# A change to a kernel

A Trainium2 kernel in raw Bass. Each change is traced through the code before it is run; then its result is given, and at the end why.

## The inputs

From the reference program:

~~~python
D_MODEL = 1024
BATCH = 1
SEQ = 1024
DEPTH = 1
DEC_BATCH = 8
DEC_SEQ = 1
PAST_LEN = 8192
PAGE_SIZE = 128
MIX_WIDTH = D_MODEL
HGRN_WIDTH = MIX_WIDTH // 2
HGRN_HEADS = 4
HGRN_DK = HGRN_WIDTH // HGRN_HEADS
HGRN_DV = HGRN_WIDTH // HGRN_HEADS
HGRN_CHUNK = 64
POOL_WIDTH = MIX_WIDTH - HGRN_WIDTH
POOL_WINDOWS = (2, 4, 8, 16)
POOL_GROUPS = len(POOL_WINDOWS)
POOL_GROUP_DIM = POOL_WIDTH // POOL_GROUPS
POOL_STATE = max(POOL_WINDOWS) - 1
IN_PROJ = 4 * HGRN_WIDTH + POOL_WIDTH
MEM_LEN = 256
X_HEADS = 4
X_HEAD_DIM = D_MODEL // X_HEADS
D_FF = -(-8 * D_MODEL // (3 * 256)) * 256
EPS = 1e-6
kernel_name = "hgrn2_pool_hybrid_decode_step"
_drawn_inputs = setup_inputs
def setup_inputs(seed: int = 0) -> dict:
    key = jax.random.key(seed)
    ks = jax.random.split(key, 24)
    f32 = jnp.float32
    nrm = lambda k, s, sc: jax.random.normal(k, s, f32) * sc
    gain = lambda k, s: 1.0 + 0.02 * jax.random.normal(k, s, f32)
    return {
        "x_prompt": nrm(ks[0], (BATCH, SEQ, D_MODEL), 1.0),
        "x_sample": nrm(ks[1], (DEC_BATCH, DEC_SEQ, D_MODEL), 1.0),
        "mem_prompt": nrm(ks[2], (BATCH, MEM_LEN, D_MODEL), 1.0),
        "state_hgrn": nrm(ks[3], (DEPTH, DEC_BATCH, HGRN_HEADS, HGRN_DK, HGRN_DV), 0.3),
        "state_pool": nrm(ks[4], (DEPTH, DEC_BATCH, POOL_STATE, POOL_WIDTH), 1.0),
        "cache_mem_k": nrm(ks[5], (DEPTH, DEC_BATCH, MEM_LEN, X_HEADS, X_HEAD_DIM), 1.0),
        "cache_mem_v": nrm(ks[6], (DEPTH, DEC_BATCH, MEM_LEN, X_HEADS, X_HEAD_DIM), 1.0),
        "g_mix": gain(ks[7], (DEPTH, D_MODEL)),
        "w_in": nrm(ks[8], (DEPTH, D_MODEL, IN_PROJ), D_MODEL ** -0.5),
        "hgrn_lb": nrm(ks[9], (DEPTH + 1, HGRN_WIDTH), 0.1),
        "hgrn_norm": gain(ks[10], (DEPTH, HGRN_WIDTH)),
        "pool_mix": nrm(ks[11], (DEPTH, POOL_GROUPS, POOL_GROUP_DIM, POOL_GROUP_DIM), POOL_GROUP_DIM ** -0.5),
        "pool_scale": gain(ks[12], (DEPTH, POOL_WIDTH)),
        "w_out": nrm(ks[13], (DEPTH, MIX_WIDTH, D_MODEL), MIX_WIDTH ** -0.5),
        "g_mem": gain(ks[14], (DEPTH, D_MODEL)),
        "w_mem_kv": nrm(ks[15], (DEPTH, D_MODEL, 2 * D_MODEL), D_MODEL ** -0.5),
        "g_cross": gain(ks[16], (DEPTH, D_MODEL)),
        "w_cq": nrm(ks[17], (DEPTH, D_MODEL, D_MODEL), D_MODEL ** -0.5),
        "w_co": nrm(ks[18], (DEPTH, D_MODEL, D_MODEL), D_MODEL ** -0.5),
        "g_ffn": gain(ks[19], (DEPTH, D_MODEL)),
        "w_ffn_in": nrm(ks[20], (DEPTH, D_MODEL, 2 * D_FF), D_MODEL ** -0.5),
        "w_ffn_out": nrm(ks[21], (DEPTH, D_FF, D_MODEL), D_FF ** -0.5),
        "g_final": gain(ks[22], (D_MODEL,)),
    }
def setup_inputs(seed=0):
    import zlib
    import numpy as np
    out = dict(_drawn_inputs(seed))
    spreads = {}
    factors = {'hgrn_norm': 8.0,
     'pool_scale': 5.286,
     'g_mem': 2.876,
     'g_cross': 8.0,
     'g_ffn': 4.561,
     'g_final': 2.816}
    for name, (base, spread) in spreads.items():
        noise = np.random.default_rng([zlib.crc32(name.encode()), seed]).standard_normal(out[name].shape)
        drawn = base * np.exp(spread * noise) if base else spread * noise
        out[name] = __import__('jax').numpy.asarray(drawn.astype(out[name].dtype))
    for name, factor in factors.items():
        out[name] = (out[name] * factor).astype(out[name].dtype)
    return out
~~~

## The kernel

This version passes the check below. Parts that the changes do not touch are left out, as marked.

~~~python
from contextlib import ExitStack
import numpy as np
import concourse.bass as bass
from concourse import mybir
from concourse.alu_op_type import AluOpType as ALU
ACT = mybir.ActivationFunctionType
F32 = mybir.dt.float32
F32R = mybir.dt.float32r
I32 = mybir.dt.int32
AX_X = mybir.AxisListType.X
P = 128
D = 1024
KB = D // P
TP = 1024
NS = 8
T = TP + NS
CH = 344
NC = T // CH
H = 4
W = 512
# ... lines 21 to 24 left out
PAST = 15
M = 256
XD = 256
# ... lines 28 to 49 left out
    n, done, scaled = 0, 4, 0
    for p in ph:
        p.first, p.done, p.scaled = n, done, scaled
# ... lines 53 to 56 left out
def hybrid_layer(nc, t):
# ... lines 58 to 60 left out
    after = {a.name: b for a, b in zip(phases, phases[1:])}
    after["in0"] = None
    TAIL = ph[f"in{FB - 1}"]
    with ExitStack() as ctx:
        def sem(name):
            return ctx.enter_context(nc.semaphore(name))
        base = 16512
        spot = [base]
        def put(name, shape, dt=F32, at=None):
            free = int(np.prod(shape[1:])) * 4
            off = spot[0] if at is None else at
            if at is None:
                spot[0] += (free + 31) // 32 * 32
            assert off + free <= 229344, (name, off + free)
            return nc.alloc_sbuf_tensor_at(name, list(shape), dt, offset=off)
# ... lines 76 to 82 left out
        ident = put("ident", [P, P])
# ... lines 84 to 89 left out
        gmem = put("gmem", [P, KB])
# ... lines 91 to 99 left out
        comb = put("comb", [P, 32])
# ... lines 101 to 104 left out
        Z = T * 4
# ... lines 106 to 122 left out
        pa = put("pa", [P, TP], at=r0 + 14 * Z)
        pb = put("pb", [P, TP], at=r0 + 15 * Z)
        utok = put("utok", [32, W], at=r0 + 13 * Z)
# ... lines 126 to 130 left out
        r2 = r0 + 16 * Z
        sqacc = put("sqacc", [P, T], at=r2)
        xnew = put("xnew", [P, 2, CH], at=r2 + Z)
        xsq = put("xsq", [P, 2, CH], at=r2 + Z + 2 * CH * 4)
        qT = put("qT", [P, KB, T], at=r0)
        o_lo = put("o_lo", [P, KB, T], F32R, at=r0)
        o_hi = put("o_hi", [P, KB, T], F32R, at=r0 + 8 * Z)
        g2 = r0 + 8 * Z
# ... lines 139 to 147 stand in the diff
        qs = put("qs", [P, KB, P], at=r2 + 24576)
        pr = put("pr", [P, H, XD], at=r2 + 24576 + 4096)
        prT = put("prT", [P, KB, P], at=r2 + 24576 + 8192)
        smax = put("smax", [P, H], at=r2 + 24576 + 13312)
        nmax = put("nmax", [P, H], at=r2 + 24576 + 13312 + 32)
        den = put("den", [P, H], at=r2 + 24576 + 13312 + 64)
        rden = put("rden", [P, H], at=r2 + 24576 + 13312 + 96)
        kc = [put(f"kc{n}", [P, D], at=g2 + 24576 + n * 4096) for n in range(2)]
        v_at = (r2 + 38400, r2 + 8192)
        vc = [[put(f"vc{g}{s}", [P, D], at=v_at[g] + s * 4096) for s in range(2)] for g in range(2)]
        raw_b = put("raw_b", [P, 2, KB, P], at=r2 + 16384)
        raw_v = put("raw_v", [P, 2, KB, P], at=r2 + 8192)
        keys = [vc[0], kc]
        ssc = put("ssc", [P, 2, NS * H], at=r2 + 38016)
        sst = put("sst", [32, 8], at=r2 + 38272)
# ... lines 163 to 169 stand in the diff
        s_lo = put("s_lo", [P, KB, T], F32R, at=r0)
        s_hi = put("s_hi", [P, KB, T], F32R, at=r0 + 8 * Z)
        acc = put("acc", [P, KB, T], at=r2)
# ... lines 173 to 179 left out
        xsq2 = put("xsq2", [P, 2, CH], at=r2 + Z)
        raw7 = [put("raw_c", [P, 2, KB, P], at=g2), raw]
        wh7 = [w_hi[n // 2][:, KP * (n % 2):KP * (n % 2 + 1), :] for n in range(4)]
        wl7 = [w_lo[n // 2][:, KP * (n % 2):KP * (n % 2 + 1), :] for n in range(4)]
        for n in range(3):
            wh7.append(put(f"wh7_{n}", [P, KP, P], F32R, at=g2 + 8192 + n * 4096)[:, :, :])
# ... lines 186 to 208 left out
        pm = ctx.enter_context(nc.psum_tensor("pm", [P, 8, 512], F32))
        bank = [pm[:, b, :] for b in range(8)]
        def wide(b0, n=2):
            return pm[:, b0:b0 + n, :].rearrange("p b c -> p (b c)")
# ... lines 213 to 218 left out
        evac = sem("evac")
# ... lines 220 to 234 left out
        rb_made = sem("rb_made")
# ... lines 236 to 248 left out
        turned = sem("turned")
# ... lines 250 to 285 left out
        sq_made = sem("sq_made")
        sq_added = sem("sq_added")
# ... lines 288 to 294 stand in the diff
        kv_turned = sem("kv_turned")
        kv_nat = sem("kv_nat")
        kn_out = sem("kn_out")
# ... lines 298 to 333 left out
        so_out = sem("so_out")
# ... lines 335 to 432 left out
        def _(sp):
            def load_stripe(p, i, s, wait=True):
# ... lines 435 to 441 left out
                src = v[:, :, bass.ds(i * step + (off + extra), P)]
                if p.name == "kv":
                    dst, arrived, _ = raw_slot(p, i, s)
                    sp.dma_start(dst, src).then_inc(arrived, 16)
                else:
                    sp.dma_start(raw[:, s, 0:kb, :], src).then_inc(raw_in[s], 16)
# ... lines 448 to 454 left out
            for n in range(9):
                t0, rows = y_block(n)
# ... lines 457 to 460 left out
            sp.dma_start(xt[8][own:rows, :], t["x_sample"].rearrange("b o d -> (b o) d")).then_inc(xt_in[2], 16)
# ... lines 462 to 534 left out
            for p in phases:
# ... lines 536 to 558 left out
                if p.name == "gu":
                    for n in range(p.stripes):
# ... lines 561 to 566 left out
                        if n == 6:
                            sp.wait_ge(utok_made, 4)
                            sp.dma_start(t["pool_prompt"][0], utok[0:PAST, :]).then_inc(stored, 16)
                            sp.dma_start(t["pool_sample"][:, PAST - 1, :], utok[PAST:PAST + NS, :]).then_inc(stored, 16)
                            sp.dma_start(t["pool_sample"][:, 0:PAST - 1, :], t["state_pool"][:, 1:PAST, :]).then_inc(stored, 16)
# ... lines 572 to 576 left out
                    sp.wait_ge(S0_made, PAIRS + 1)
                    sp.dma_start(t["hgrn_prompt"][0].rearrange("h k v -> k h v"), hg["S0"][:, :, :]).then_inc(stored, 16)
                if p.name == "cq":
# ... lines 580 to 585 stand in the diff
                        sp.wait_ge(ssc_made, 2 * b + s - 2)
                    sp.dma_start(keys[b % 2][s][:, :],
                                 k_rows[b * M + s * P:b * M + (s + 1) * P, :]).then_inc(kc_in[b % 2][s], 16)
                def load_values(n, s):
                    v_rows = t["cache_mem_v"].rearrange("b m h d -> (b m) (h d)")
# ... lines 591 to 597 stand in the diff
                                 v_rows[n * M + s * P:n * M + (s + 1) * P, :]).then_inc(vc_in[n % 2][s], 16)
                if p.name == "cq":
                    for s in range(2):
# ... lines 601 to 605 left out
                if p.name == "kv":
                    sp.wait_ge(mem_step, 6)
# ... lines 608 to 631 left out
                elif p.name != "kv":
                    with sp.Fori(at, p.stripes // 2) as i:
# ... lines 634 to 646 stand in the diff
                            load_values(n, s)
            for n, (c, k1) in enumerate(Y_SENT):
                k0 = Y_SENT[n - 1][1] + 1 if n and Y_SENT[n - 1][0] == c else 0
                part_of_y = (slice(None), slice(k0, k1 + 1), slice(c * CH, (c + 1) * CH))
                sp.wait_ge(y_made, n + 1)
                sp.dma_start(t["y_cols"][part_of_y], acc[part_of_y]).then_inc(y_out[c], 16)
# ... lines 653 to 655 left out
            sp.wait_ge(kn_out, 16)
# ... lines 657 to 672 left out
        def _(pool):
            pool.memset(ident[:, :], 0.0).then_inc(setup, 1)
# ... lines 675 to 690 left out
            pool.tensor_tensor(sel[:, :], ident[0:64, 0:NS], ident[0:64, 32:32 + NS], ALU.add).then_inc(sel_made, 1)
# ... lines 692 to 702 left out
            def v_copy(i, s):
                p_ = 2 * i + s
                pool.wait_ge(evac, ph["gu"].done)
                pool.wait_ge(turned, p_ + 1)
# ... lines 707 to 713 left out
            def sample_v():
                pool.memset(vdup[:, :, :], 0.0).then_inc(vd_made, 1)
                pool.memset(qz[:, :, :, :], 0.0).then_inc(qz_made, 1)
                pool.wait_ge(evac, ph["qfi"].done + 8 * NC)
                pool.wait_ge(vd_made, 1)
                pool.tensor_copy(vdup[:, :, 0:NS], i_[:, :, TP:T])
                pool.tensor_copy(vdup[:, :, 32:32 + NS], i_[:, :, TP:T]).then_inc(vd_made, 1)
            steps = [0]
            def pooling(g):
# ... lines 723 to 731 left out
                pool.wait_ge(evac, ph["gu"].done + NC * (g + 1))
# ... lines 733 to 758 left out
            def final_squares():
                pool.wait_ge(fprod, 3 * NC)
                pool.memset(sqfin[:, :], 0.0).then_inc(fsq_added, 1)
                def one(i, s, c, e, slot):
                    a = acc[:, bass.ds(2 * i + s, 1), c * CH:(c + 1) * CH].squeeze(1)
                    pool.wait_ge(evac, p.done + e + 1)
# ... lines 765 to 787 left out
            def sample_values():
                pool.wait_ge(evac, p.done)
# ... lines 790 to 852 left out
            for p in phases:
                if p.name == "out":
                    mixer_end()
                if p.name in ("out", "co"):
                    pool.wait_ge(evac, p.done + 1)
# ... lines 858 to 906 left out
        def _(act):
            def split_hi(p, i, s, free):
                src, arrived, count = raw_slot(p, i, s) if p.name == "kv" else raw_slot(p, 0, s)
# ... lines 910 to 914 left out
                act.activation(w_hi[s][:, :, :], src, ACT.Copy).then_inc(hi_made, 1)
# ... lines 916 to 926 left out
            def x_square(n):
                rows = y_block(n)[1]
# ... lines 929 to 931 left out
                act.activation(junk[0:rows, :], xt[n][0:rows, :], ACT.Square, accum_out=ss[0:rows, n:n + 1]).then_inc(x_sq, 1)
            def x_round(n):
                c, (k0, k1) = n // 3, PARTS[n % 3]
                act.wait_ge(x_in[n], 16)
                act.activation(x_hi[:, k0:k1, c * CH:(c + 1) * CH], xc[:, c, k0:k1, :], ACT.Copy).then_inc(x_rounded, 1)
            def x_factors(c):
                act.wait_ge(x_sq, 4 * c + 3)
                r_ = rtok[:, 3 * c:3 * c + 3]
                act.activation(r_, ss[:, 3 * c:3 * c + 3], ACT.Ln, scale=1.0 / D, bias=eps[:, 0:1]).then_inc(x_sq, 1)
# ... lines 941 to 963 left out
            def silu(h):
                act.wait_ge(evac, p.done + NC * (8 + h + 1))
                act.activation(q_[:, h, :], q_[:, h, :], ACT.Silu).then_inc(q_act, 1)
            for m in range(2, p.stripes):
# ... lines 968 to 971 left out
                if m == 5:
                    act.wait_ge(evac, p.done + 12)
# ... lines 974 to 976 left out
                    for h in range(H):
                        act.activation(f_[:, h, :], f_[:, h, :], ACT.Copy, scale=omlb[:, h:h + 1]).then_inc(k_act, 1)
# ... lines 979 to 981 left out
            def gates(i, s):
# ... lines 983 to 987 left out
                act.wait_ge(turned, n + 1)
# ... lines 989 to 998 left out
            def kv_read(i, s):
                n = 2 * i + s
                act.wait_ge(turned, n + 2)
                act.wait_ge(o_done, n + 2)
                act.activation(hg["kt"][:, :, :], bank[3].rearrange("p (h c) -> p h c", h=H), ACT.Copy)
                act.activation(hg["vt"][:, :, :], bank[4].rearrange("p (h c) -> p h c", h=H),
                               ACT.Copy).then_inc(kv_out, 1)
# ... lines 1006 to 1023 left out
            def u_rows(g):
# ... lines 1025 to 1028 left out
                act.activation(utok[0:23, g * P:(g + 1) * P], bank[4][0:23, 0:P], ACT.Copy).then_inc(utok_made, 1)
# ... lines 1030 to 1040 left out
            act.wait_ge(evac, p.done + 7 * NC)
            act.activation(g_[:, 0:3, :], g_[:, 0:3, :], ACT.Sigmoid).then_inc(g_act, 1)
            act.wait_ge(evac, p.done + 7 * NC + 2)
            act.activation(g_[:, 3, 0:2 * CH], g_[:, 3, 0:2 * CH], ACT.Sigmoid).then_inc(g_act, 1)
            def mixer_end():
                def round_a(c):
                    for h in range(H):
                        act.wait_ge(*((og_made, h + 1) if c == 0 else (og2_made, H * (c - 1) + h + 1)))
                        act.activation(y_hi[:, h, cols(c)], q_[:, h, cols(c)],
                                       ACT.Copy).then_inc(yhi_made if c == 0 else yhi2_made, 1)
# ... lines 1051 to 1057 left out
                act.wait_ge(evac, ph["gu"].done + 8 * NC)
# ... lines 1059 to 1067 left out
            def norm_factors(n):
# ... lines 1069 to 1071 left out
                act.wait_ge(evac, ph["cq"].done if n == 1 else ph["in0"].done)
                act.activation(r3_, pm[:, 3:6, 0:CH], ACT.Ln, scale=1.0 / D, bias=eps[:, 0:1]).then_inc(rb_made, 1)
                act.wait_ge(rb_made, 2 * n)
                act.activation(r3_, r3_, ACT.Exp, scale=-0.5).then_inc(rb_made, 1)
# ... lines 1076 to 1082 left out
            def memory_in():
                for n in range(2):
                    act.wait_ge(mem_in, 32)
# ... lines 1086 to 1090 left out
                act.activation(rtok[:, 9:11], ss[:, 9:11], ACT.Ln, scale=1.0 / D, bias=eps[:, 0:1]).then_inc(mem_sq, 1)
                act.wait_ge(mem_sq, 3)
                act.activation(rtok[:, 9:11], rtok[:, 9:11], ACT.Exp, scale=-0.5).then_inc(mem_sq, 1)
            def q_block(n):
                if not first(n):
                    act.wait_ge(sc_done, n)
                act.wait_ge(evac, ph["kv"].done)
                act.activation(qs[:, :, :], qT[:, :, n * P:(n + 1) * P], ACT.Copy).then_inc(qs_made, 1)
            def exps(n):
# ... lines 1100 to 1102 left out
                for h in range(H):
                    last = act.activation(pr[:, h, :], wide(0)[:, h * XD:(h + 1) * XD], ACT.Exp, scale=SCALE,
                                          bias=nmax[:, h:h + 1], accum_out=den[:, h:h + 1])
                last.then_inc(ex_made, 1)
            def keys_values(p):
                act.wait_ge(qd_zero, 1)
                act.wait_ge(evac, ph["kv"].done)
                act.activation(qdup[:, :, 0:NS], qT[:, :, TP:T], ACT.Copy)
                act.activation(qdup[:, :, 32:32 + NS], qT[:, :, TP:T], ACT.Copy).then_inc(qd_made, 1)
                for i in range(p.stripes // 2):
                    split_next(p, i, 0, False)
# ... lines 1114 to 1121 stand in the diff
                        q_block(1)
                        act.wait_ge(sq_w, NS)
                        exps(0)
                    if i < 7:
# ... lines 1126 to 1135 stand in the diff
                    act.activation(prT[:, :, :], wide(2).rearrange("p (k c) -> p k c", k=KB), ACT.Copy).then_inc(pt_out, 1)
                    if n + 1 < PAIRS:
                        exps(n + 1)
# ... lines 1139 to 1143 left out
            def silu_chunk(p, i, c, row):
                act.wait_ge(evac, p.done + 6 * i + c + 1)
                cc = row[:, c * CH:(c + 1) * CH]
                act.activation(cc, cc, ACT.Silu).then_inc(silu_made, 1)
            def token_hi(k):
                act.wait_ge(t_dve, OLD + 4 * (k // 4) + 4)
                act.wait_ge(mm_done, ph["in0"].done)
                act.activation(th[:, k, :], xf[:, k, :], ACT.Copy).then_inc(th_made, 1)
            def weight_hi(i, par, n):
# ... lines 1153 to 1160 left out
                act.activation(wh7[n], weight_part(i, par, n), ACT.Copy).then_inc(wh7_made, 1)
# ... lines 1162 to 1181 left out
            def seven(i, par):
                if late(i, par, 1):
                    weight_hi(i, par, 6)
                for c in range(2):
# ... lines 1186 to 1188 left out
                    act.activation(part[c], bank[c][:, 0:Q], ACT.Copy).then_inc(part_made, 1)
# ... lines 1190 to 1198 left out
            def group_hi(f):
                hi, _, row = group_of(f)
                act.wait_ge(sg_in[f % 8], SG_OLD[f % 8] + 16 * (f // 8 + 1))
                act.activation(hi, row, ACT.Copy).then_inc(sg_hi, 1)
# ... lines 1203 to 1209 left out
            def sample_softmax():
                act.wait_ge(ssm, 2)
                act.activation(sp_[:, :, :], bank[7][0:32, 0:M].rearrange("p (a c) -> p a c", a=2), ACT.Exp, scale=SCALE,
                               bias=sst[:, 1:2], accum_out=sst[:, 2:3]).then_inc(sex, 1)
            for p in phases[2:]:
# ... lines 1215 to 1218 left out
                    split_only(p, lambda: (norm_factors(1), memory_in()))
                elif p.name == "kv":
# ... lines 1221 to 1227 stand in the diff
                    in_head(p)
                    sevens(act, seven)
# ... lines 1230 to 1240 left out
            for third in range(NC):
                if third == 2:
                    at = phases[-1].done + 6 * LAST
                    act.wait_ge(fsq_added, 6 * LAST + 5)
                    for s in range(2):
                        act.wait_ge(evac, at + 5 + s)
# ... lines 1247 to 1249 left out
                act.activation(r_, bank[3 + third][:, 0:CH], ACT.Ln, scale=1.0 / D, bias=eps[:, 0:1]).then_inc(yfac, 1)
# ... lines 1251 to 1253 left out
        def _(dve):
            dve.memset(ss[:, :], 1.0).then_inc(chain, 1)
            dve.memset(fac[:, 1:16], 0.0).then_inc(evac, 4)
# ... lines 1257 to 1275 left out
            def spread_factors(c):
                dve.wait_ge(x_wide, c + 1)
                dve.tensor_copy(rb[:, c * CH:(c + 1) * CH], bank[6 + c % 2][:, 0:CH]).then_inc(rb_made if c == 2 else rb_part, 1)
            def first_evac(q):
                s, c = FIRST_CHUNKS[q]
                dve.wait_ge(*((rb_part, c + 1) if c < 2 else (rb_made, 1)))
                dve.wait_ge(mm_done, phases[0].done + q + 1)
                dve.tensor_tensor(proj[:, 4 + s, c * CH:(c + 1) * CH], bank[q][:, 0:CH], rb[:, c * CH:(c + 1) * CH],
                                  ALU.mult).then_inc(evac, 1)
# ... lines 1285 to 1313 left out
            def plain_evac(p, i, s, c, dst):
                dve.wait_ge(mm_done, p.done + 6 * i + 3 * s + c + 1)
                dve.tensor_tensor(dst, bank[c][:, 0:CH], rb[:, c * CH:(c + 1) * CH], ALU.mult).then_inc(evac, 1)
# ... lines 1317 to 1322 left out
            def past_sums():
                dve.wait_ge(past_turned, 1)
                for g in range(H):
                    rows = bank[4][:, g * 120:(g + 1) * 120].rearrange("p (b r) -> p b r", b=NS)
# ... lines 1327 to 1336 left out
            for m in range(2, p.stripes):
                for c in range(NC):
# ... lines 1339 to 1345 left out
                    if (m, c) == (6, 2):
                        dve.wait_ge(k_act, 1 + H)
                        dve.tensor_scalar(fs[:, :, :], f_[:, :, TP:T], -1.0, 1.0, ALU.mult, ALU.add).then_inc(fs_made, 1)
# ... lines 1349 to 1358 left out
            def decays(i, s):
# ... lines 1360 to 1365 left out
                dve.tensor_tensor(flat(hg["lf"]).rearrange("p (n c) -> p n c", c=C),
                                  b4[:, :, C - 1:C].to_broadcast([P, 8, C]), b4, ALU.subtract).then_inc(e_made, 1)
                dve.tensor_tensor(flat(hg["d"]).rearrange("p (n c) -> p n c", c=C), b4,
                                  b4[:, :, MID:MID + 1].to_broadcast([P, 8, C]), ALU.subtract).then_inc(d_made, 1)
# ... lines 1370 to 1407 left out
            dve.tensor_copy(diagonal, q_[:, :, TP:T]).then_inc(qz_made, 1)
# ... lines 1409 to 1498 left out
            def residual(p):
                at = 0 if p.name == "out" else 8 * NC
                def body(i, last):
                    for s in range(2):
                        for c in range(NC):
# ... lines 1504 to 1510 left out
                            dve.tensor_tensor(xn, bank[c][:, 0:CH], xh.bitcast(F32), ALU.add).then_inc(evac, 1)
                            dve.wait_ge(evac, p.done + e + 1)
# ... lines 1513 to 1529 left out
            def queries(p):
                split_lo((p, 0, 1))
                dve.wait_ge(rb_made, 3)
                def body(i, last):
# ... lines 1534 to 1538 left out
                                if n and not (first(i) and s == 0):
                                    split_lo(n)
                    if first(i):
# ... lines 1542 to 1560 stand in the diff
                dve.tensor_copy(rbm[:, :], bank[7][:, 0:M]).then_inc(rbm_made, 1)
                dve.wait_ge(rbm_made, 1)
            def sample_scores(i, s):
# ... lines 1564 to 1566 left out
                for h in range(H):
                    kk = keys[i % 2][s][:, h * XD:(h + 1) * XD]
                    last = dve.tensor_tensor_reduce(kk, kk, wide((2, 6)[i % 2])[:, h * XD:(h + 1) * XD], 1.0, 0.0,
                                                    ALU.mult, ALU.add, ssc[:, s, i * H + h:i * H + h + 1])
                last.then_inc(ssc_made, 1)
            def maxima(n):
                dve.wait_ge(sc_done, n + 1)
                dve.tensor_reduce(smax[:, :], wide(0).rearrange("p (h m) -> p h m", h=H), AX_X,
# ... lines 1575 to 1583 left out
            def keys_values(p):
                def turned_evac(j):
                    dve.wait_ge(mm_done, p.done + j + 1)
                    dve.tensor_tensor(kvT[:, j, :], bank[4 + j % 2][:, 0:M], rbm[:, :], ALU.mult).then_inc(evac, 1)
# ... lines 1588 to 1601 left out
            def attention():
                def outputs_(n):
                    dve.wait_ge(pv_done, n + 2)
                    src = wide(4).rearrange("p (k c) -> p k c", k=KB)
                    oh = o_hi[:, :, n * P:(n + 1) * P]
                    dve.tensor_scalar(oh, src, 1.0, None, ALU.mult).then_inc(pv_hi, 1)
                    dve.wait_ge(pv_hi, n + 1)
                    dve.tensor_tensor(o_lo[:, :, n * P:(n + 1) * P], src, oh.bitcast(F32), ALU.subtract).then_inc(pv_out, 1)
                def sample_maxima():
                    dve.wait_ge(ssc_turned, 1)
                    dve.tensor_reduce(sst[:, 0:1], bank[7][0:32, 0:M], AX_X, ALU.max).then_inc(ssm, 1)
# ... lines 1613 to 1622 left out
                for n in range(PAIRS):
# ... lines 1624 to 1629 left out
                    if n == 0:
                        dve.wait_ge(kn_out, 16)
# ... lines 1632 to 1634 left out
                    if n == 2:
                        sample_turned()
                    outputs_(n)
                    if n == 1:
                        sample_normalize()
                dve.wait_ge(so_turned, 1)
                src = bank[7][:, 0:256].rearrange("p (k b h) -> p k b h", k=KB, h=H)
                for h in range(H):
                    last = dve.tensor_copy(o_hi[:, 2 * h:2 * h + 2, TP:T], src[:, 2 * h:2 * h + 2, :, h])
                last.then_inc(so_made, 1)
                dve.wait_ge(so_made, 1)
                for h in range(H):
                    last = dve.tensor_tensor(o_lo[:, 2 * h:2 * h + 2, TP:T], src[:, 2 * h:2 * h + 2, :, h],
                                             o_hi[:, 2 * h:2 * h + 2, TP:T].bitcast(F32), ALU.subtract)
                last.then_inc(so_made, 1)
            def classical(p, row, rows, n0, between):
                for i in range(p.stripes // 2):
                    for c in range(NC):
                        if i:
# ... lines 1654 to 1656 left out
                    for c in range(NC):
                        b = rows[i][:, c * CH:(c + 1) * CH]
                        n = NC * (n0 + i) + c + 1
                        plain_evac(p, i, 1, c, b)
                        dve.wait_ge(evac, p.done + 6 * i + 3 + c + 1)
# ... lines 1662 to 1672 left out
            def in_head(p):
# ... lines 1674 to 1676 left out
                dve.wait_ge(rb_made, 5)
# ... lines 1678 to 1755 left out
            def last_pair():
                p = phases[-1]
                split_lo((p, LAST, 1))
                for q, (s, c) in enumerate(LAST_PAIR):
                    a = acc[:, 2 * LAST + s, c * CH:(c + 1) * CH]
                    dve.wait_ge(mm_done, p.done + 6 * LAST + q + 1)
                    dve.tensor_tensor(a, bank[q % 3][:, 0:CH], a, ALU.add).then_inc(evac, 1)
# ... lines 1763 to 1771 left out
            def ffn_down(p):
# ... lines 1773 to 1776 left out
                else:
                    dve.wait_ge(acc_made, 8 * NC)
                    dve.wait_ge(evac, p.done)
                def body(i, last):
# ... lines 1781 to 1783 left out
                    for s in range(2):
                        for c in range(NC):
# ... lines 1786 to 1790 left out
                            dve.tensor_tensor(a, bank[c][:, 0:CH], add, ALU.add).then_inc(evac, 1)
                            if first:
                                dve.wait_ge(evac, p.done + e + 1)
# ... lines 1794 to 1823 left out
        def _(pe):
# ... lines 1825 to 1832 left out
            def chunk(p, i, s, c, hi, lo, kb=KB):
                if c == 0:
                    pe.wait_ge(lo_made, p.first + 2 * i + s + 1)
                pe.wait_ge(evac, p.done + 6 * i + 3 * s - 2 + c)
                stripe_chunk(p, i, s, c, hi, lo, kb)
            def spread_rows(c):
# ... lines 1839 to 1841 left out
                for n in range(3 * c, 3 * c + 3):
                    t0, rows = y_block(n)
# ... lines 1844 to 1869 left out
            for c in range(NC):
                if c == 0:
                    pe.wait_ge(lo_made, 3)
                pe.wait_ge(evac, ph["qfi"].done + 1 + c)
# ... lines 1874 to 1911 left out
            def turn(i, s):
# ... lines 1913 to 1920 left out
                last.then_inc(turned, 1)
# ... lines 1922 to 1954 left out
            def turn_sample_outputs():
                pe.wait_ge(os_made, 1)
                pe.wait_ge(kv_out, 1)
                pe.transpose(bank[4][:, 0:P], otok[:, :], ident[:, :]).then_inc(os_done, 1)
# ... lines 1959 to 1968 left out
            def turn_u(g):
                pe.wait_ge(evac, ph["gu"].done + NC * (g + 1))
                pe.transpose(bank[4][0:23, 0:P], u_[:, g, TP - PAST:T], ident[:, :]).then_inc(u_turned, 1)
# ... lines 1972 to 2004 left out
            def mixer_end():
# ... lines 2006 to 2009 left out
                pe.wait_ge(evac, ph["gu"].done + 8 * NC)
# ... lines 2011 to 2042 left out
            def seven(i, par):
# ... lines 2044 to 2061 left out
                def taken(q, head_done=None):
                    def ready(c):
                        if late(i, par, 1):
                            pe.wait_ge(quad_made, lin(i, par, 14, q + c + 1 - 14))
                        elif head_done is not None:
                            pe.wait_ge(evac, head.done + 6 * HEAD - head_done + c)
                    return ready
                prod(0, x_part(0, 0), taken(6, 2))
                prod(1, x_part(1, 0), taken(10, 0) if late(i, par, 1) else lambda c: pe.wait_ge(evac, head.done + 6 * HEAD))
                if not late(i, par, 1):
                    pe.wait_ge(tl_made, OLD + 8)
                prod(2, t_part(1), taken(12))
                prod(3, t_part(2), taken(4))
                prod(4, t_part(3), lambda c: pe.wait_ge(part_made, lin(i, par, 2, c + 1)))
# ... lines 2076 to 2087 stand in the diff
                                     ident[:, :], start=True, stop=True)
                last.then_inc(rbm_wide, 1)
            def scores_(n):
# ... lines 2091 to 2093 left out
                for h in range(H):
                    for d in range(2):
                        last = pe.matmul(wide(0)[:, h * XD:(h + 1) * XD], qs[:, 2 * h + d, :], kvT[:, 2 * h + d, :],
                                         start=(d == 0), stop=(d == 1))
# ... lines 2098 to 2105 stand in the diff
                    if b >= 2:
                        pe.wait_ge(ssc_made, 2 * b - 1)
                    for d in range(2):
                        last = pe.matmul(bank[(2, 6)[b % 2] + d][:, :], sel[:, b:b + 1].to_broadcast([64, P]),
                                         qn[:, d * 512:(d + 1) * 512], start=True, stop=True)
                    last.then_inc(sq_w, 1)
                for i in range(p.stripes // 2):
                    for s in range(2):
                        pe.wait_ge(lo_made, p.first + 2 * i + s + 1)
                        pe.wait_ge(evac, p.done + 2 * i + s - 1)
                        stripe_chunk(p, i, s, 0, m_hi, m_lo, cols=M, out=bank[4 + s][:, 0:M])
                        if i == 0 and s == 0:
                            pe.wait_ge(qd_made, 1)
                            for k in range(KB):
                                last = pe.matmul(wide(2)[0:64, k * P:(k + 1) * P], qdup[:, k, :], ident[:, :],
                                                 start=True, stop=True)
                            last.then_inc(qn_turned, 1)
                        if i and s == 0:
                            sample_q(i)
                    if i == 0:
# ... lines 2126 to 2150 stand in the diff
                                                ident[:, :])
                    last.then_inc(pt_done, 1)
                def values(n):
# ... lines 2154 to 2160 stand in the diff
                                last = pe.matmul(wide(4)[:, (2 * h + d) * P:(2 * h + d + 1) * P],
                                                 vnat[:, a, h * XD + d * P:h * XD + (d + 1) * P], prT[:, 2 * h + a, :],
                                                 start=(a == 0), stop=(a == 1))
                    last.then_inc(pv_done, 1)
                def turn_scores():
                    pe.wait_ge(ssc_made, 2 * NS + 1)
                    for a in range(2):
                        last = pe.transpose(bank[7][0:32, a * P:(a + 1) * P], ssc[:, a, :], ident[:, :])
                    last.then_inc(ssc_turned, 1)
                def turn_weights():
                    pe.wait_ge(ssm, 4)
                    for a in range(2):
                        last = pe.transpose(bank[7][:, 256 + a * 32:256 + (a + 1) * 32], sp_[:, a, :], ident[0:32, 0:32])
                    last.then_inc(sp_turned, 1)
                def sample_values(n):
                    pe.wait_ge(spz_made, n + 1)
                    for s in range(2):
# ... lines 2178 to 2188 stand in the diff
                    if 0 < n < PAIRS - 1:
                        scores_(n + 1)
# ... lines 2191 to 2196 left out
                        turn_weights()
                    for b in ((), (), (), (0,), (1, 2), (3,), (4, 5), (7,))[n]:
# ... lines 2199 to 2207 stand in the diff
                if p.name == "out":
                    mixer_end()
                    product(p, y_hi, y_lo, y_ready)
                elif p.name == "cq":
                    product(p, x_hi, x_lo, norm_sums(1), behind=memory_in)
                elif p.name == "kv":
                    pe.wait_ge(mem_step, 6)
# ... lines 2215 to 2246 left out
            def last_chunk(q):
# ... lines 2248 to 2250 left out
                pe.wait_ge(evac, p.done + 6 * LAST + q - 2)
# ... lines 2252 to 2257 left out
INS = ["x_prompt", "x_sample", "mem_prompt", "state_hgrn", "state_pool", "cache_mem_k", "cache_mem_v", "g_mix",
       "w_in", "hgrn_lb", "hgrn_norm", "pool_mix", "pool_scale", "w_out", "g_mem", "w_mem_kv", "g_cross", "w_cq",
       "w_co", "g_ffn", "w_ffn_in", "w_ffn_out", "g_final"]
PER_LAYER = {"state_hgrn", "state_pool", "cache_mem_k", "cache_mem_v", "g_mix", "w_in", "hgrn_norm", "pool_mix",
# ... lines 2262 to 2268 stand in the diff
    from concourse.bass_utils import run_bass_kernel_spmd
    nc = bacc.Bacc("TRN2", target_bir_lowering=False, num_devices=1)
    arrays, t = {}, {}
    for name in INS:
        arrays["in_" + name] = a = np.ascontiguousarray(inputs[name])
        t[name] = nc.dram_tensor("in_" + name, a.shape, mybir.dt.from_np(a.dtype), kind="ExternalInput").ap()
    for name, shape in OUTS:
        t[name] = nc.dram_tensor("out_" + name, shape, F32, kind="ExternalOutput").ap()
# ... lines 2277 to 2285 stand in the diff
~~~

## The check

Each version is built for the chip and then run in the instruction-level simulator with its race detector on. The run must end, and the outputs must be finite and agree with the reference within bounds. A version can fail by a data race, a semaphore race, a deadlock, NaN or inf, wrong values, a read of memory that it has not written, or a refusal by the build. The simulator fills memory that was never written with NaN and refuses most reads of bytes that still belong to an earlier tile.

## Change 1, to the kernel above

~~~diff
--- before.py
+++ after.py
@@ -139,9 +139,8 @@
         m_hi = put("m_hi", [P, KB, M], F32R, at=g2)
         m_lo = put("m_lo", [P, KB, M], F32R, at=g2 + 8192)
         mtok = put("mtok", [P, 2, D], at=g2 + 16384)
-        mf = put("mf", [P, KB, P], at=g2 + 24576)
+        memc = [put(f"memc{n}", [P, KB, P], at=(g2 + 24576, r2 + 32768)[n]) for n in range(2)]
         mjunk = put("mjunk", [P, D], at=g2 + 28672)
-        knat = put("knat", [P, 2, D], at=g2 + 16384)
         kvT = put("kvT", [P, 16, M], at=r2)
         vnat = put("vnat", [P, 2, D], at=r2 + 16384)
         rbm = put("rbm", [P, M], at=r2 + 24576 + 12288)
@@ -163,7 +162,7 @@
         qdup = put("qdup", [P, KB, 64], at=r2 + 24576)
         qn = put("qn", [64, D], F32R, at=r2 + 24576 + 4096)
         sp_ = put("sp_", [NS * H, 2, P], at=r2 + 24576 + 12288)
-        so = put("so", [3 * NS * H, D], at=r2)
+        so = put("so", [P, D], at=r2)
         smask = keep[:, 0:256].rearrange("p (b c) -> p b c", b=NS)
         spT = keep[:, 256:320].rearrange("p (a c) -> p a c", a=2)
         spz = keep[:, 320:384].rearrange("p (a c) -> p a c", a=2)
@@ -288,7 +287,7 @@
         sq_wide = sem("sq_wide")
         mem_in = sem("mem_in")
         mem_sq = sem("mem_sq")
-        mem_turned = sem("mem_turned")
+        memc_in = sem("memc_in")
         mem_step = sem("mem_step")
         rbm_wide = sem("rbm_wide")
         rbm_made = sem("rbm_made")
@@ -580,6 +579,8 @@
                     sp.wait_ge(mm_done, p.done)
                     for n in range(2):
                         sp.dma_start(mtok[:, n, :], t["mem_prompt"][0, n * P:(n + 1) * P, :]).then_inc(mem_in, 16)
+                    for n in range(2):
+                        sp.dma_start(memc[n][:, :, :], t["mem_cols"][n]).then_inc(memc_in, 16)
                 def load_keys(b, s):
                     k_rows = t["cache_mem_k"].rearrange("b m h d -> (b m) (h d)")
                     if b >= 2:
@@ -591,7 +592,7 @@
                     if n == 0:
                         sp.wait_ge(ssc_made, 2 * 6 + s + 2)
                     if n == 1:
-                        sp.wait_ge(kv_turned, 4)
+                        sp.wait_ge(kv_turned, 2)
                     if n >= 2:
                         sp.wait_ge(sv_done, 2 * n + s - 3)
                     sp.dma_start(vc[n % 2][s][:, :],
@@ -634,13 +635,13 @@
                         for s in range(2):
                             load_stripe(p, i, s)
                 if p.name == "kv":
-                    sp.wait_ge(kv_nat, 2)
-                    sp.dma_start(t["mem_k"][0].rearrange("(a p) h d -> p a (h d)", p=P), knat[:, :, :]).then_inc(kn_out, 16)
+                    sp.wait_ge(evac, p.done + KB)
+                    sp.dma_start(t["mem_k_cols"], kvT[:, 0:KB, :]).then_inc(kn_out, 16)
                     load_stripe(ph["co"], 0, 0)
                     load_stripe(ph["co"], 0, 1)
                     for s in range(2):
                         load_values(0, s)
-                    sp.wait_ge(kv_nat, 4)
+                    sp.wait_ge(kv_nat, 2)
                     sp.dma_start(t["mem_v"][0].rearrange("(a p) h d -> p a (h d)", p=P), vnat[:, :, :]).then_inc(stored, 16)
                     for n in range(1, NS):
                         for s in range(2):
@@ -1114,8 +1115,6 @@
                     if i == 0:
                         act.wait_ge(qn_turned, 1)
                         act.activation(qn[:, :], wide(2)[0:64, :], ACT.Copy).then_inc(qn_hi, 1)
-                    if i in (5, 6):
-                        natural(i - 5)
                     if i == 6:
                         q_block(0)
                     if i == 7:
@@ -1126,10 +1125,10 @@
                         split_next(p, i, 1, False)
             def natural(x):
                 act.wait_ge(kv_turned, x + 1)
-                act.activation((knat, vnat)[x // 2][:, x % 2, :], wide((0, 0, 2, 4)[x]), ACT.Copy).then_inc(kv_nat, 1)
+                act.activation(vnat[:, x, :], wide((2, 4)[x]), ACT.Copy).then_inc(kv_nat, 1)
             def attention():
-                natural(2)
-                natural(3)
+                natural(0)
+                natural(1)
                 for n in range(PAIRS):
                     act.wait_ge(pt_done, n + 1)
                     act.wait_ge(pv_done, n + 1)
@@ -1221,7 +1220,9 @@
                     keys_values(p)
                     attention()
                     act.wait_ge(sv_done, 2 * NS)
-                    act.activation(so[:, :], wide(6)[0:3 * NS * H, :], ACT.Copy).then_inc(so_out, 1)
+                    for d in range(2):
+                        rows = slice(64 * d, 64 * d + 64)
+                        act.activation(so[rows, d * 512:(d + 1) * 512], bank[6 + d][rows, :], ACT.Copy).then_inc(so_out, 1)
                 elif p.name == "co":
                     split_only(p)
                 elif p.name == "in0":
@@ -1542,19 +1543,18 @@
                         memory_in()
                 pairs(dve, p, body, peel=True)
             def memory_in():
+                dve.wait_ge(memc_in, 32)
                 for n in range(2):
-                    dve.wait_ge(mem_turned, n + 1)
-                    if n:
-                        dve.wait_ge(mem_step, 3)
-                    dve.tensor_tensor(mf[:, :, :], wide(3 + 2 * n).rearrange("p (k c) -> p k c", k=KB),
-                                      gmem[:, :].unsqueeze(2).to_broadcast([P, KB, P]), ALU.mult).then_inc(mem_step, 1)
+                    mf = memc[n]
+                    dve.tensor_tensor(mf[:, :, :], mf[:, :, :], gmem[:, :].unsqueeze(2).to_broadcast([P, KB, P]),
+                                      ALU.mult).then_inc(mem_step, 1)
                     dve.wait_ge(mem_step, 3 * n + 1)
                     mh, ml = m_hi[:, :, n * P:(n + 1) * P], m_lo[:, :, n * P:(n + 1) * P]
                     dve.tensor_copy(mh, mf[:, :, :]).then_inc(mem_step, 1)
                     dve.wait_ge(mem_step, 3 * n + 2)
                     dve.tensor_tensor(ml, mf[:, :, :], mh.bitcast(F32), ALU.subtract).then_inc(mem_step, 1)
                 dve.wait_ge(setup, 10)
-                dve.tensor_reduce(comb[0:96, :], ident[0:96, 0:96].rearrange("p (j c) -> p c j", j=3), AX_X,
+                dve.tensor_reduce(comb[:, :], ident[:, :].rearrange("p (j c) -> p c j", j=4), AX_X,
                                   ALU.add).then_inc(comb_made, 1)
                 dve.wait_ge(rbm_wide, 1)
                 dve.wait_ge(stored, 16 * 4)
@@ -2076,12 +2076,6 @@
                 prod(5, t_part(0), lambda c: pe.wait_ge(quad_made, lin(i, par, 14, 1 + c)))
                 prod(6, x_part(1, 1), lambda c: pe.wait_ge(quad_made, lin(i, par, 14, 3 + c)))
             def memory_in():
-                pe.wait_ge(mem_in, 32)
-                pe.wait_ge(rb_made, 3)
-                for n in range(2):
-                    for k in range(KB):
-                        last = pe.transpose(wide(3 + 2 * n)[:, k * P:(k + 1) * P], mtok[:, n, k * P:(k + 1) * P], ident[:, :])
-                    last.then_inc(mem_turned, 1)
                 pe.wait_ge(mem_sq, 4)
                 for n in range(2):
                     last = pe.matmul(bank[7][:, n * P:(n + 1) * P], rtok[:, 9 + n:10 + n].to_broadcast([P, P]),
@@ -2098,8 +2092,7 @@
                 last.then_inc(sc_done, 1)
             def turn_kv(x):
                 for k in range(KB):
-                    last = pe.transpose(wide((0, 0, 2, 4)[x])[:, k * P:(k + 1) * P],
-                                        kvT[:, 8 * (x // 2) + k, (x % 2) * P:(x % 2 + 1) * P], ident[:, :])
+                    last = pe.transpose(wide((2, 4)[x])[:, k * P:(k + 1) * P], kvT[:, KB + k, x * P:(x + 1) * P], ident[:, :])
                 last.then_inc(kv_turned, 1)
             def keys_values(p):
                 def sample_q(b):
@@ -2126,25 +2119,19 @@
                         pe.wait_ge(qn_made, 1)
                         pe.wait_ge(comb_made, 1)
                         sample_q(0)
-                    if i == 4:
-                        pe.wait_ge(evac, p.done + 8)
-                        turn_kv(0)
-                    if i == 5:
-                        pe.wait_ge(kv_nat, 1)
-                        turn_kv(1)
                     if i == 6:
-                        pe.wait_ge(kv_nat, 2)
+                        pe.wait_ge(evac, p.done + KB)
                         scores_(0)
                 scores_(1)
                 pe.wait_ge(ssc_made, 2 * (NS - 1) + 1)
                 pe.wait_ge(evac, ph["co"].done)
-                turn_kv(2)
-                turn_kv(3)
+                turn_kv(0)
+                turn_kv(1)
             def attention():
                 def turn_p(n):
                     pe.wait_ge(p_made, n + 1)
                     if n == 0:
-                        pe.wait_ge(kv_nat, 3)
+                        pe.wait_ge(kv_nat, 1)
                     for h in range(H):
                         for a in range(2):
                             last = pe.transpose(wide(2)[:, (2 * h + a) * P:(2 * h + a + 1) * P], pr[:, h, a * P:(a + 1) * P],
@@ -2154,7 +2141,7 @@
                     pe.wait_ge(pt_out, n + 1)
                     pe.wait_ge(pv_out, n + 1)
                     if n == 0:
-                        pe.wait_ge(kv_nat, 4)
+                        pe.wait_ge(kv_nat, 2)
                     for h in range(H):
                         for d in range(2):
                             for a in range(2):
@@ -2178,11 +2165,9 @@
                         pe.wait_ge(vc_in[n % 2][s], V_BASE[n % 2] + 16 * (n // 2 + 1))
                     for d in range(2):
                         for s in range(2):
-                            g = (n + 2 * d + s) % 3
+                            g = 2 * d + s
                             last = pe.matmul(bank[6 + d][32 * g:32 * g + NS * H, :], spz[:, s, :],
-                                             vc[n % 2][s][:, d * 512:(d + 1) * 512],
-                                             start=(n + s < 2 and n == 0) or (n == 1 and s == 1),
-                                             stop=(n == NS - 1) or (n == NS - 2 and s == 0))
+                                             vc[n % 2][s][:, d * 512:(d + 1) * 512], start=n == 0, stop=n == NS - 1)
                             if d == 1:
                                 last.then_inc(sv_done, 1)
                 for n in range(PAIRS):
@@ -2199,9 +2184,10 @@
                         sample_values(b)
                     values(n)
             def sample_turn():
-                pe.wait_ge(so_out, 1)
+                pe.wait_ge(so_out, 2)
                 for k in range(KB):
-                    last = pe.matmul(bank[7][:, k * 32:(k + 1) * 32], so[:, k * P:(k + 1) * P], comb[0:96, :],
+                    rows = slice(64 * (k // 4), 64 * (k // 4) + 64)
+                    last = pe.matmul(bank[7][:, k * 32:(k + 1) * 32], so[rows, k * P:(k + 1) * P], comb[rows, :],
                                      start=True, stop=True)
                 last.then_inc(so_turned, 1)
             for p in phases[2:]:
@@ -2262,7 +2248,7 @@
              "pool_scale", "w_out", "g_mem", "w_mem_kv", "g_cross", "w_cq", "w_co", "g_ffn", "w_ffn_in", "w_ffn_out",
              "hgrn_prompt", "pool_prompt", "mem_k", "mem_v", "hgrn_sample", "pool_sample"}
 OUTS = [("y_cols", (P, KB, T)), ("hgrn_prompt", (1, 1, H, P, P)),
-        ("pool_prompt", (1, 1, PAST, W)), ("mem_k", (1, 1, M, H, XD)), ("mem_v", (1, 1, M, H, XD)),
+        ("pool_prompt", (1, 1, PAST, W)), ("mem_k_cols", (P, KB, M)), ("mem_v", (1, 1, M, H, XD)),
         ("hgrn_sample", (1, NS, H, P, P)), ("pool_sample", (1, NS, PAST, W))]
 def kernel(**inputs):
     import concourse.bacc as bacc
@@ -2277,9 +2263,13 @@
     x = np.concatenate([inputs["x_prompt"].reshape(TP, D), inputs["x_sample"].reshape(NS, D)], axis=0)
     arrays["in_x_cols"] = a = np.ascontiguousarray(x.reshape(NC, CH, KB, P).transpose(0, 3, 2, 1))
     t["x_cols"] = nc.dram_tensor("in_x_cols", a.shape, mybir.dt.from_np(a.dtype), kind="ExternalInput").ap()
+    m = inputs["mem_prompt"].reshape(2, P, KB, P)
+    arrays["in_mem_cols"] = a = np.ascontiguousarray(m.transpose(0, 3, 2, 1))
+    t["mem_cols"] = nc.dram_tensor("in_mem_cols", a.shape, mybir.dt.from_np(a.dtype), kind="ExternalInput").ap()
     t["s_rows"] = nc.dram_tensor("s_rows", (P, FB, T), F32).ap()
     hybrid_layer(nc, t)
     r = run_bass_kernel_spmd(nc, [arrays], core_ids=[0])
-    outs = [r.results[0]["out_" + name] for name, _ in OUTS]
-    y = np.ascontiguousarray(outs[0].transpose(2, 1, 0)).reshape(T, D)
-    return (y[:TP].reshape(1, TP, D), y[TP:].reshape(NS, 1, D)) + tuple(outs[1:])
+    outs = {name: r.results[0]["out_" + name] for name, _ in OUTS}
+    y = np.ascontiguousarray(outs["y_cols"].transpose(2, 1, 0)).reshape(T, D)
+    outs["mem_k_cols"] = np.ascontiguousarray(outs["mem_k_cols"].transpose(2, 1, 0)).reshape(1, 1, M, H, XD)
+    return (y[:TP].reshape(1, TP, D), y[TP:].reshape(NS, 1, D)) + tuple(outs[name] for name, _ in OUTS[1:])
~~~

### Trace

1. Hunks in order.
   - Layout: `mf` becomes `memc[0]` (g2+24576) and `memc[1]` (r2+32768). `knat` goes. `so` grows from 96 to 128 partitions at r2.
   - Semaphores: `mem_turned` goes, `memc_in` comes.
   - SP: two `memc` loads. `load_values` for n=1 waits `kv_turned` 2 instead of 4. K is stored from `kvT[:, 0:KB, :]`. The V store waits `kv_nat` 2.
   - Act: `natural` handles V only. `so` is copied in two halves, giving two `so_out` increments.
   - DVE: `memory_in` multiplies `memc` in place. `comb` covers 128 partitions.
   - PE: the memory transposes and both K turns go, and `scores_(0)` waits on `evac`. `sample_values` uses g=2d+s. `sample_turn` has K=64.
   - Host: `in_mem_cols` and `mem_k_cols`.

2. Host shapes. `m` is [2, 128 tokens, 8, 128], and `transpose(0, 3, 2, 1)` gives [n, channel p, k, token]. Each `t["mem_cols"][n]` is [128, 8, 128], matching `memc[n]`. The store `kvT[:, 0:KB, :]` is [128, 8, 256]. On return, `transpose(2, 1, 0)` gives [token, k, p], so channel = 128k+p, and the reshape to H, XD is the natural one. The output dict keeps the order of `OUTS`, so mem_k stays third after y. `PER_LAYER` still names `mem_k` and not `mem_k_cols`. The new array has no layer axis, so it needs no stripping. How the set is applied is left out.

3. DVE chain in `memory_in`. Both loads raise `memc_in` by 16, and the wait is for 32, the full total, so no partial count is trusted. For n=0 the multiply makes `mem_step` 1, the copy waits 1 and makes 2, and the subtract waits 2 and makes 3. For n=1 the waits are 4 and 5 and the end is 6. The second multiply has its own buffer, so the removed wait for 3 has nothing left to protect. PE and SP still wait `mem_step` 6 before kv. The multiply reads and writes identical addresses, so no shifted overlap occurs. The load that brings in `gmem` is in omitted lines.

4. Removed PE waits. `memory_in` on PE had `mem_in` 32 and `rb_made` 3. The remaining matmul writes bank 7 from `rtok` and waits `mem_sq` 4. Act runs `norm_factors(1), memory_in()` in that order. Its own `mem_in` wait and semaphore chain end in `mem_sq` 4. PE no longer touches banks 3 to 6 or `mtok` here. DVE waited `rb_made` 3 at the start of `queries`. Closed.

5. Can the `memc` loads hit live bytes? They follow `sp.wait_ge(mm_done, p.done)` on SP, where all "out" matmuls have completed.
   - `memc[0]`: Z is 4128, so g2+24576 to g2+28672 crosses `pa` at r0+14Z = g2+24768. `pa` belongs to pooling, whose results feed the mixer and then the "out" matmuls. `utok` (g2+20640 to 22688) is below it.
   - `memc[1]`: r2+32768 to r2+36864 is the place of `prT`, whose first write comes after `pt_done`, long after `mem_step` 6. `rbm` starts at r2+36864, exactly at the end. `sqacc`, `xnew` and `xsq` end at r2+9632. `raw_b` ends at r2+24576, `qdup` at r2+26624, `qn` at r2+32768. None overlaps.

6. A remaining question on `memc[1]`: DVE waits `stored` 64 before writing `rbm`. The visible stores are two from `utok`, one DRAM copy and one from `hg["S0"]`, so `S0` probably lies somewhere in the r2 area. If any of it is in r2+32768..36864, the new load's order against the `S0` store would have to be shown, and SP shows no wait for `stored` between them. The placement of `hg` is left out. The printed lines show no overlap, but this cannot be fully closed.

7. K store. SP waits `evac` p.done+8. Each stripe j raises `evac` once, so kvT[0:8] is complete. Readers are PE scores only. Later writers in this area include `vc[1]`, starting at r2+8192 (exactly past the 8192 bytes of K), and `so` at r2. Is `so` ordered after the DMA? DVE waits `kn_out` 16 at n==0 before `outputs_(0)`. PE `values(n)` waits `pv_out` n+1, and later `sv_done` increments follow that. Act waits `sv_done` 16 before writing `so`. `acc` and `sqacc` come later still, after DVE progress in co. Closed by the `kn_out` wait.

8. The `kv_turned` count. PE runs `turn_kv(0)` and `turn_kv(1)`, total 2. They read kvT[8:16] at r2+8192..16384, and `load_values(1, s)` overwrites that after `kv_turned` 2. The old fourth turn is the new second. Act `natural(0)` waits 1 and `natural(1)` waits 2, making `kv_nat` 1 and 2. `turn_p(0)` reuses banks 2 and 3 after `kv_nat` 1, `values(0)` reuses 4 and 5 after `kv_nat` 2, and the V store waits 2. The banks are free for the turns: `ssc_made` 15 covers b=6 on banks 2, 3, and `evac` `ph["co"].done` covers banks 4, 5.

9. Banks 0 and 1. The K turns left them, so `scores_(0)` is their first kv use. `pe.wait_ge(evac, p.done + KB)` covers both the data and the earlier evacuations. `q_block(0)` is still called at i==6 on Act. With the naturals gone from i=5 and 6, Act has fewer waits and no cycle appears. `scores_(1)` keeps its own omitted waits.

10. Sample values. For d=0, g=0,1, bank 6 partitions 0 and 32. For d=1, g=2,3, bank 7 partitions 64 and 96. Each (d, s) pair owns one bank × quadrant from n=0 (`start`) to n=7 (`stop`), so each start clears only its own quadrant by the Trainium skill's PSUM rule. Is start 96 legal? "TensorE: Matmul & The Clock Gate" lists 0/32/64/96 as output starts, and M is 32, so it fits to 127. Bank 7's softmax columns are consumed before `spz_made`.
    `sv_done` after n: order d0s0, d0s1, d1s0, d1s1. Its first tick means both reads of `vc[..][0]` are done, and n=2, s=0 waits 1. At the end it is 16.

11. Final sum. Act copies bank 6 rows 0..63 to so[0:64, 0:512] and bank 7 rows 64..127 to so[64:128, 512:1024], with `so_out` 2. PE waits 2. For k=0..3 the rows are 0:64, for k=4..7 they are 64:128, so only written quarters are read. Both operands start on the same partition, 0 or 64. `comb[p, c]` sums ident[p, 32j+c] over j=0..3, which is 1 exactly at c = p mod 32. The K=64 product adds quadrants s=0 and s=1, which is the wanted sum. PE overwrites bank 7 only after Act has read it.

12. Weighing. No certain fault stands. Counts, banks and shapes agree. The riskiest new access is the early DMA into `memc[1]`. `mm_done` orders it after the matmuls, but its distance from `hg["S0"]` is in omitted lines. The second risk is the write at partition 96, which the listed start partitions allow. The forecast is a pass, with a race at `memc[1]` as the main alternative.

Verdict before the run: it passes the check (chance of passing: 75 in 100).

### Result

The version failed with a data race.

~~~text
PsumBankConflict: PSUM bank conflict (core 0): PE WRITE(pm) and the earlier PE WRITE(pm) both use PSUM bank 7, partitions 0-31, and nothing orders them: the earlier instruction is PE instruction #3690 and engine PE is only synchronized with PE instructions through #3646. PSUM collision: two Tensor Engine matmuls from different row tiles (stationary operands at SBUF partitions 0 and 64, tiling mode 64x128) write the same PSUM bank quadrant (partitions 0-127 and 0-127) without ordering. The PE array runs different row tiles of one tiling mode concurrently; on trn2 this is NRT error 1004 (PSUM_COLLISION) at 4 or more fp32 columns per matmul and silently wrong sums at 1-2 columns.
Prior Instruction I-8621 :  PE Matmult out=[dt.float32@pm_set+3680:[[4096, 128], [1, 32]]] in=[dt.float32@comb_73_set:[[32, 64], [1, 32]], dt.float32@so_148_set+384:[[1024, 64], [1, 128]]] start_tensor_calc=True stop_tensor_calc=True tile_size=(64, 128) tile_position=(0, 0) 
Current Instruction I-8622 :  PE Matmult out=[dt.float32@pm_set+3712:[[4096, 128], [1, 32]]] in=[dt.float32@comb_73_set+2048:[[32, 64], [1, 32]], dt.float32@so_148_set+66048:[[1024, 64], [1, 128]]] start_tensor_calc=True stop_tensor_calc=True tile_size=(64, 128) tile_position=(64, 0) 
~~~

## Trying a fix

The message names two PE matmuls into `pm` bank 7 with nothing between them. Bank 7 starts at column 3584, so the prior output at 3680 is k=3 of `sample_turn`, and the current one at 3712 is k=4. The change's `rows = slice(64 * (k // 4), 64 * (k // 4) + 64)` puts k=0..3 on row tile (0, 0) and k=4..7 on (64, 0). Each output still spans all 128 partitions. `so_out` 2 orders only Act's copies before both groups, and PE queue order does not separate row tiles. Columns being disjoint does not help within a bank. A repair can make k=4 wait until k=3 has completed. Separate banks would need new free-bank proofs and a new DVE read, so one wait in this loop is smaller. The other printed short products stay on row tile 0.

~~~diff
--- before.py
+++ after.py
@@ -2188,4 +2188,7 @@
                 for k in range(KB):
                     rows = slice(64 * (k // 4), 64 * (k // 4) + 64)
+                    if k == 4:
+                        last.then_inc(so_out, 1)
+                        pe.wait_ge(so_out, 3)
                     last = pe.matmul(bank[7][:, k * 32:(k + 1) * 32], so[rows, k * P:(k + 1) * P], comb[rows, :],
                                      start=True, stop=True)
~~~

At k=4, `last` is the k=3 matmul. Its completion raises `so_out` from 2 to 3, and PE waits for that, so the two row tiles no longer overlap. The added increment follows PE's wait for 2, hence both Act increments, so an earlier count stays sound. `so_turned` still ends at 1 for DVE. The remaining risks are a left-out exact use of `so_out` and a later fault in the co phase or outputs. A pass is likely. Chance of passing: 85 in 100.

The patched version passed the check.

The run confirms that a wait between k=3 and k=4 closes the conflict and that `so_out` can carry a third increment. It does not cover a chip, where the patched version was not run. The patch cures the fault, since the second row tile now starts after the first has finished in bank 7. It gives up their overlap. Bank 6, which Act has read by `so_out` 2, might have held one half, if no left-out line uses it then and DVE read that half from there.

## Why change 1 failed

The deciding rule is in the message and in the Trainium skill's "PSUM — Partial Sum Buffer": different row tiles of one tiling mode may not write one quadrant of a bank at the same time. The old lines used `comb[0:96, :]` and 96 rows of `so`, so all eight products shared one row tile.

A chip would be harmed: the page reports error 1004 at 4 or more fp32 columns, and these have 32. This kernel was not run on one.

The trace in hindsight. Step 11 went wrong. It wrote "Both operands start on the same partition, 0 or 64" and treated this only as operand alignment. About the shared output bank it asked only whether Act had read it, and not whether two row tiles may write it together. Step 12's "Counts, banks and shapes agree" repeats that error for the banks.

Step 10 applied the bank × quadrant rule only to `start` flags. Its matmuls sit in different column quadrants, and neither run raised anything there.

Step 5 listed neighbours of `memc[0]` but omitted `kc[0]`, which starts at the same g2+24576. The old `mf` had that address too, and SP waits `mem_step` 6 ahead of the first key loads into it, which are left out.

Step 6's worry about `hg["S0"]` and `memc[1]` is not confirmed. The patched version keeps that layout and passed.

To carry over. When a change splits a TensorE contraction so that its matmuls take operands from different start partitions, such as 0 and 64 here, list each one's row tile, output bank and output quadrants. Where two row tiles of one tiling mode would write the same quadrant of one bank, give them different PSUM banks or put a wait between them, even when their columns are disjoint.
